# A change to a kernel

A Trainium2 kernel in raw Bass. Each change is traced through the code before it is run; then its result is given, and at the end why.

## The inputs

From the reference program:

~~~python
D_MODEL = 1024
BATCH = 1
SEQ = 128
DEPTH = 2
DEC_BATCH = 1
DEC_SEQ = 128
PAST_LEN = 128
GRID_W = 64
N_EVEN = (DEPTH + 1) // 2
N_ODD = DEPTH // 2
A_WIDTH = D_MODEL // 2
A_HEAD = 64
A_HEADS = A_WIDTH // A_HEAD
DECAY_LORA = 64
ICLR_LORA = 64
GATE_LORA = 128
GN_EPS = 64e-5
B_WIDTH = D_MODEL - A_WIDTH
CONV_W = 31
A_COLS = 3 * A_WIDTH + 2 * DECAY_LORA + 2 * ICLR_LORA + GATE_LORA
A_SPLITS = (A_WIDTH, 2 * A_WIDTH, 3 * A_WIDTH, 3 * A_WIDTH + 2 * DECAY_LORA,
            3 * A_WIDTH + 2 * DECAY_LORA + 2 * ICLR_LORA)
EVEN_IN = A_COLS + 2 * B_WIDTH
C_HEAD = 64
C_HEADS = D_MODEL // (2 * C_HEAD)
C_INNER = C_HEADS * 2 * C_HEAD
ROPE_BASE = 10000.0
RMS_EPS = 1e-5
N_GROUPS = 4
EXPERTS_PER_GROUP = 8
N_EXPERTS = N_GROUPS * EXPERTS_PER_GROUP
TOP_K_INNER = 2
EXPERT_FF = 256
LN_EPS = 1e-5
DEEPNORM_ALPHA = (2 * DEPTH) ** 0.25
DEEPNORM_BETA = (8 * DEPTH) ** -0.25
F32 = jnp.float32
kernel_name = 'hybrid_rwkv7_conformer_diffattn_hmoe_dit_step'
~~~

The reference program's inputs, by name, type and shape:

~~~text
x_prompt: float32 [1, 128, 1024]
x_sample: float32 [1, 128, 1024]
state_wkv: float32 [1, 1, 2, 8, 64, 64]
cache_k: float32 [1, 1, 128, 8, 128]
cache_v: float32 [1, 1, 128, 8, 128]
c: float32 [1, 1024]
c_ctx: float32 [1024]
mod_w: float32 [2, 1024, 6144]
mod_b: float32 [2, 6144]
ln1_g: float32 [2, 1024]
ln1_b: float32 [2, 1024]
ln2_g: float32 [2, 1024]
ln2_b: float32 [2, 1024]
ev_in_w: float32 [1, 1024, 2944]
ev_pw_b: float32 [1, 1024]
ev_ts_mu: float32 [1, 1920]
ev_w0: float32 [1, 2, 512]
ev_w_up: float32 [1, 2, 64, 512]
ev_a0: float32 [1, 2, 512]
ev_a_up: float32 [1, 2, 64, 512]
ev_g_up: float32 [1, 128, 512]
ev_k_k: float32 [1, 512]
ev_k_a: float32 [1, 512]
ev_r_k: float32 [1, 8, 64]
ev_gn_g: float32 [1, 512]
ev_gn_b: float32 [1, 512]
ev_dw_w: float32 [1, 31, 512]
ev_dw_b: float32 [1, 512]
ev_cln_g: float32 [1, 512]
ev_cln_b: float32 [1, 512]
ev_out_w: float32 [1, 1024, 1024]
od_in_w: float32 [1, 1024, 3072]
od_lq1: float32 [1, 64]
od_lk1: float32 [1, 64]
od_lq2: float32 [1, 64]
od_lk2: float32 [1, 64]
od_subln_g: float32 [1, 128]
od_out_w: float32 [1, 1024, 1024]
rg_w: float32 [2, 1024, 4]
rg_b: float32 [2, 4]
re_w: float32 [2, 1024, 32]
re_b: float32 [2, 32]
ffn_w_gate: float32 [2, 32, 1024, 256]
ffn_w_up: float32 [2, 32, 1024, 256]
ffn_w_down: float32 [2, 32, 256, 1024]
~~~

## The kernel

This version passes the check below. Parts that the changes do not touch are left out, as marked.

~~~python
from contextlib import ExitStack
import numpy as np
import concourse.bass as bass
from concourse import mybir
F32 = mybir.dt.float32
I32 = mybir.dt.int32
ALU = mybir.AluOpType
ACT = mybir.ActivationFunctionType
AX = mybir.AxisListType.X
P = 128
D = 1024
KT = D // P
T = 128
NS = 2
H = 8
HD = 64
AW = 512
AT = AW // P
CONV_W = 31
PADC = CONV_W // 2
GN_EPS = 64e-5
LN_EPS = 1e-5
RMS_EPS = 1e-5
ALPHA = 4 ** 0.25
NG, EPG = 4, 8
NE = NG * EPG
FF = 256
CH = 64
GRID_W = 64
ROPE_BASE = 10000.0
LAM_INIT = 0.8 - 0.6 * float(np.exp(-0.3))
E_HALF = float(np.exp(-0.5))
WD, AD, GD = 12, 13, 14
TILES = [WD, AD, GD] + [4, 5, 6, 7] + [0, 1, 2, 3] + [8, 9, 10, 11]
for _t in range(AT):
    TILES += [15 + _t, 19 + _t]
NPA = 15
V_MU, V_PW, V_A0, V_KK, V_KA, V_RK, V_DB, V_DW = 0, 15, 23, 31, 35, 39, 43, 47
NVEC = V_DW + CONV_W * AT
C_ID, C_SU, C_SL, C_UI, C_LI = 0, 128, 256, 384, 512
C_CUM, C_BLK, C_HSEL, C_IOTA, C_ONE = 640, 770, 898, 930, 1058
C_SEL, C_G4 = 1186, 1442
NCST = C_G4 + 64
# ... lines 44 to 64 left out
def rope_tables():
    nf = HD // 4
    inv = ROPE_BASE ** (-np.arange(nf, dtype=np.float64) / nf)
    tok = np.arange(T)
    pos = np.stack([tok // GRID_W, tok % GRID_W], 1)
    ang = pos[:, :, None] * inv[None, None, :]
    return np.stack([np.cos(ang), np.sin(ang)], 1).reshape(T, 4 * nf).astype(np.float32)
class Banks:
    def __init__(self, ps, banks, filled, drained):
        self.ps, self.banks, self.filled, self.drained = ps, banks, filled, drained
        self.no, self.by, self.nth, self.order = {}, {}, {}, []
        self.count = {e: 0 for e in drained}
        self.seen = {}
    def add(self, key, by):
        assert key not in self.no, key
        self.no[key] = len(self.order)
        self.order.append(key)
        self.by[key] = by
        self.count[by] += 1
        self.nth[key] = self.count[by]
    def bank(self, key):
        return self.ps[:, self.banks[self.no[key] % len(self.banks)], :]
    def wait_free(self, pe, key):
        n = self.no[key] - len(self.banks)
        if n >= 0:
            old = self.order[n]
            pe.wait_ge(self.drained[self.by[old]], self.nth[old])
    def wait_filled(self, eng, key):
        eng.wait_ge(self.filled, self.no[key] + 1)
    def drained_by(self, ins, key):
        by = self.by[key]
        self.seen[by] = self.seen.get(by, 0) + 1
        assert self.seen[by] == self.nth[key], key
        ins.then_inc(self.drained[by], 1)
    def wait_drained(self, eng, key):
        eng.wait_ge(self.drained[self.by[key]], self.nth[key])
def copy3(eng, BK, key, hT, s, k0):
    BK.wait_filled(eng, key)
    dst = hT[:, k0:k0 + 4, s * T:(s + 1) * T]
    src = BK.bank(key).rearrange("p (k n) -> p k n", k=4)
    if BK.by[key] == "act":
        BK.drained_by(eng.activation(dst, src, ACT.Copy), key)
    else:
        BK.drained_by(eng.tensor_copy(dst, src), key)
class Steps:
    def __init__(self, eng, sem):
        self.eng, self.sem, self.n = eng, sem, 0
    def inc(self, ins):
        self.n += 1
        ins.then_inc(self.sem, 1)
        return self.n
    def wait(self, n=None):
        self.eng.wait_ge(self.sem, self.n if n is None else n)
    def link(self, ins):
        self.inc(ins)
        self.wait()
ARENA = 53110
def build(nc, a, o, dbg=None):
    ctx = ExitStack()
    sems = {}
    def S(name):
        if name not in sems:
            sems[name] = ctx.enter_context(nc.semaphore(name))
        return sems[name]
    arena = ctx.enter_context(nc.sbuf_tensor("arena", [P, ARENA], F32))
    meta = ctx.enter_context(nc.sbuf_tensor("meta", [1, 2, 48], I32))
    ps = ctx.enter_context(nc.psum_tensor("ps", [P, 8, 512], F32))
    top = [0]
    def region(n):
        at = top[0]
        top[0] += n
        assert top[0] <= ARENA, top[0]
        return at
    def view(at, n, pattern=None, **sizes):
        v = arena[:, at:at + n]
        return v.rearrange(pattern, **sizes) if pattern else v
# ... lines 141 to 160 left out
    SCR = ARENA - scr
    def sv(at, n, pattern=None, **sizes):
        assert at + n <= SCR, (at + n, SCR)
        return view(scr + at, n, pattern, **sizes)
    ident = cst[:, C_ID:C_ID + P]
    SU, SL = cst[:, C_SU:C_SU + P], cst[:, C_SL:C_SL + P]
    UI, LI = cst[:, C_UI:C_UI + P], cst[:, C_LI:C_LI + P]
# ... lines 168 to 171 left out
    BK = Banks(ps, [0, 1, 2, 3, 4, 5], filled, {"act": S("drained_act"), "dve": S("drained_dve")})
    chunks = []
    def chunk(name, src, cols, last):
        chunks.append((name, src, cols, last))
# ... lines 176 to 198 left out
    def slot(name):
        i = at_chunk[name]
        cols = chunks[i][2]
        return ring[:, i % 3, 0:8 * cols].rearrange("p (k n) -> p k n", k=KT)
    def wait_chunk(pe, name):
        i = at_chunk[name]
        pe.wait_ge(ring_ld[i % 3], 16 * (i // 3 + 1))
    def load_chunk(sp, i):
        name, src, cols, _ = chunks[i]
        if i >= 3:
            BK.wait_filled(sp, chunks[i - 3][3])
        sp.dma_start(ring[:, i % 3, 0:8 * cols], src).then_inc(ring_ld[i % 3], 16)
    def plan_mod(l, c):
        BK.add(("mod", l, c), "dve")
    def plan_fold(l, c):
        if c // 2 in (2, 5):
            BK.add(("gate", l, c), "act")
        elif c % 2:
            BK.add(("modT", l, c // 2), "dve")
    def gate_slot(l, part):
        return {(0, 2): 0, (0, 5): 1, (1, 2): 2, (1, 5): 3}[(l, part)]
# ... lines 220 to 226 left out
    PROJECTION = (pa(*range(11)) + [("w", 0, 0), ("w", 0, 1)] + pa(11) + [("w", 1, 0), ("w", 1, 1)] + pa(12)
                  + [("ss", 0), ("ss", 1)] + pa(13) + [("a", 0, 0), ("a", 0, 1)] + pa(14) + [("a", 1, 0), ("a", 1, 1)]
                  + [("pb", 0)] + cum(0) + [("pb", 1)] + cum(1) + [("V", 0), ("V", 1), ("pb", 2), ("pb", 3), ("bonus",)])
    for key in PROJECTION:
        BK.add(key, {"pb": "dve", "w": "dve", "ss": "dve", "bonus": "dve"}.get(key[0], "act"))
    PAIRS = [(s, z) for s in range(NS) for z in range(2)]
    LEVELS = 7
    slots = [(s, z, j) for (s, z) in PAIRS for j in range(LEVELS - 2)]
    rest = [(0, c) for c in range(4, 12)] + [(1, c) for c in range(12)]
    mod_after = dict(zip(slots, rest))
    fold_in = {(s, z, j + 1): lc for (s, z, j), lc in mod_after.items()}
    for (s, z) in PAIRS:
        for i in range(4):
            for g in range(2):
                BK.add(("gram", s, z, g, i), "dve")
        for g in range(2):
            BK.add(("L", s, z, g, 0), "dve")
        for g in range(2):
            BK.add(("B", s, z, g), "act")
        for j in range(LEVELS):
            for g in range(2):
                BK.add(("X", s, z, g, j), "dve")
                if j < LEVELS - 1:
                    BK.add(("L", s, z, g, j + 1), "act")
                    BK.add(("LT", s, z, g, j + 1), "dve")
                if g == 0 and (s, z, j) in fold_in:
                    plan_fold(*fold_in[(s, z, j)])
            if (s, z, j) in mod_after:
                plan_mod(*mod_after[(s, z, j)])
        if s == 0:
            for g in range(2):
                BK.add(("fT", z, g), "act")
                BK.add(("st", z, g), "act")
        if z == 1:
            BK.add(("g", s), "dve")
    for s in range(NS):
        BK.add(("cT", s), "dve")
    for s in range(NS):
        for n in range(2):
            BK.add(("gbc", 0, 0, s, n), "act")
    for s in range(NS):
        for h2 in range(2):
            BK.add(("oT", 0, s, h2), "act" if h2 == 0 else "dve")
    def plan_mix(l):
        for s in range(NS):
            for n in range(2):
                BK.add(("mix", l, s, n), "dve")
# ... lines 274 to 318 left out
    MOD_ORDER = [(k[1], k[2]) for k in BK.order if k[0] == "mod"]
    MODS = [("mod", l, c) for l, c in MOD_ORDER]
    assert MODS == [n for n, *_ in chunks if n[0] == "mod"]
    OPS = sv(0, 8192, "p (z t s c n) -> p z t s c n", z=2, t=AT, s=NS, c=4)
# ... lines 323 to 329 left out
    PA = sv(PA_at, 3840, "p (t n) -> p t n", t=NPA)
    K_, R_, V_ = PA[:, 3:7, :], PA[:, 7:11, :], PA[:, 11:15, :]
    cln = sv(PA_at + 768, 1024, "p (g n) -> p g n", g=2)
    gnp = sv(PA_at + 1792, 1024, "p (g n) -> p g n", g=2)
    fint = view(gbc_at + 1024, 1024, "p (t c n) -> p t c n", t=AT, c=2)
    finq = sv(PA_at + 2816, 1024, "p (g t c n) -> p g t c n", g=2, t=AT, c=2)
    OB = sv(12032, 1024, "p (s n) -> p s n", s=NS)
    VT = sv(13056, 1024, "p (s n) -> p s n", s=NS)
    PRE = 14080
    FG = sv(PRE, 4128, "p (f z t s n) -> p f z t s n", f=2, z=2, t=AT, s=NS)
    Ab = sv(PRE + 4128, 2048, "p (z t n) -> p z t n", z=2, t=AT)
    KZ = sv(PRE + 6176, 2048, "p (z t n) -> p z t n", z=2, t=AT)
    KK = sv(PRE + 8224, 1024, "p (t n) -> p t n", t=AT)
    MAT = sv(PRE, 4096, "p (g i c n) -> p g i c n", g=2, i=4, c=4)
    LS = sv(PRE + 4096, 2048, "p (g b i n) -> p g b i n", g=2, b=2, i=4)
    LT = sv(PRE + 6144, 2048, "p (g b i n) -> p g b i n", g=2, b=2, i=4)
    XS = sv(PRE + 8192, 1024, "p (g b n) -> p g b n", g=2, b=2)
    S0 = sv(PRE + 9248, 512, "p (z t n) -> p z t n", z=2, t=AT)
    STS = sv(PRE + 9760, 512, "p (b n) -> p b n", b=2)
    w0b = view(gbc_at, 1024, "p (z n) -> p z n", z=2)
    CONV = view(gbc_at, 1024, "p (t n) -> p t n", t=AT)
    prod = view(gbc_at + 1024, 1024, "p (t n) -> p t n", t=AT)
    yb, tb = view(gbc_at + 1024, 512), view(gbc_at + 1536, 512)
# ... lines 353 to 357 left out
    st8 = small[:, 64:112]
    bns = small[:, 112:144]
    lns = small[:, 144:160]
    zl = sv(0, 2048, "p (s n) -> p s n", s=NS)
    QKV = sv(0, 6144, "p (s n) -> p s n", s=NS)
    QR = sv(6144, 2048, "p (q n) -> p q n", q=2)
    rt = sv(8192, 2048, "p (q n) -> p q n", q=4)
    QT = sv(10240, 2048, "p (s h n) -> p s h n", s=NS, h=H)
    KTp = sv(12288, 1024, "p (h n) -> p h n", h=H)
    KTs = sv(13312, 2048, "p (h n) -> p h n", h=H)
    CV = sv(15360, 1024)
    CK = sv(16384, 1024)
    PB = sv(17408, 2048, "p (b z m n) -> p b z m n", b=2, z=2, m=2)
    AB = sv(19456, 1024, "p (b m n) -> p b m n", b=2, m=2)
    ATb = sv(20480, 1024, "p (b n) -> p b n", b=2)
    OO = sv(21504, 2048, "p (s n) -> p s n", s=NS)
# ... lines 374 to 380 left out
    EW = sv(0, 4 * 6144, "p (b n) -> p b n", b=4)
    er = ring_at
    def ev(at, n, pattern=None, **sizes):
        assert at + n <= 8192
        return view(er + at, n, pattern, **sizes)
# ... lines 386 to 400 left out
    def norm_no(l, w, s):
        return (l * 2 + w) * 2 + s
    def bias_dma(eng, n):
        l, c = MOD_ORDER[n]
        eng.dma_start(mbias[0:2, n % 3, :], a["mod_b"][l:l + 1, c * 512:(c + 1) * 512].partition_broadcast(2))\
            .then_inc(S(f"ld_mbias{n % 3}" if n >= 3 else "ld_mbias_first"), 16)
# ... lines 407 to 434 left out
            def step(n, it, u):
                expert = [sp.value_load(meta[0:1, l, bass.ds(it * 4 + (2 * u + c + 4), 1)],
                                        min_val=0, max_val=NE - 1) for c in range(2)]
                for part, (lo, hi), done, each in (("gate_up", (0, 4096), "gu_done", 1), ("down", (4096, 6144), "down", 2)):
                    sp.wait_ge(S(f"{done}{l}"), (it * 2 + (u + 1)) * each)
                    for c in range(2):
                        sp.dma_start(EW[:, 2 * u + c, lo:hi],
                                     a["w_exp"][l, bass.ds(expert[c], 1), :, lo:hi].rearrange("e p n -> p (e n)"))\
                            .then_inc(S(f"{part}_loaded{l}_{u}"), 16)
# ... lines 444 to 455 left out
    def _(pool):
        def bias_load(n):
            BK.wait_drained(pool, MODS[n - 3])
            bias_dma(pool, n)
# ... lines 460 to 467 left out
        BK.wait_filled(pool, ("V", 1))
        pool.dma_start(cln, a["ev_cln"].partition_broadcast(P)).then_inc(S("ld_cln"), 16)
        pool.dma_start(gnp, a["ev_gn"].partition_broadcast(P)).then_inc(S("ld_gn"), 16)
        states = 0
# ... lines 472 to 480 left out
        def ln_load(l, w):
            n = l * 2 + w
            if n == 0:
                pool.wait_ge(S("conv"), CONV_W * AT)
                BK.wait_drained(pool, ("g", 1))
            else:
                pool.wait_ge(S("x_new"), 2 * n)
            pool.dma_start(lnp, a["ln"][n].partition_broadcast(P)).then_inc(S("ld_ln"), 16)
# ... lines 489 to 508 left out
    def _(pe):
        def mod(l, c):
            key = ("mod", l, c)
            wait_chunk(pe, key)
            BK.wait_free(pe, key)
            w, bank = slot(key), BK.bank(key)
            for k in range(KT):
                q = 32 * (k % 4)
                mm = pe.matmul(bank[q:q + 32, :], cond[:, k, :], w[:, k, :], start=(k < 4), stop=(k >= 4),
                               skip_group_check=True)
            mm.then_inc(filled, 1)
        def fold(l, c):
            part, half = c // 2, c % 2
            pick = cst[:, C_SEL:C_SEL + 2 * P:P]
            if part in (2, 5):
                key = ("gate", l, c)
                BK.wait_free(pe, key)
                BK.wait_drained(pe, ("mod", l, c))
                q = 32 * gate_slot(l, part)
                pe.matmul(BK.bank(key)[q:q + 2, :], pick, rowbuf[:, half * 512:half * 512 + 512], start=True, stop=True)\
                    .then_inc(filled, 1)
            elif half:
                key = ("modT", l, part)
                BK.wait_free(pe, key)
                BK.wait_drained(pe, ("mod", l, c))
                for k in range(KT):
                    mm = pe.matmul(BK.bank(key)[:, 2 * k:2 * k + 2], rowbuf[:, k * P:(k + 1) * P], pick,
                                   start=True, stop=True)
                mm.then_inc(filled, 1)
        def transposes(key, tiles, wait=None):
            BK.wait_free(pe, key)
            bank = BK.bank(key)
            for n, t in enumerate(tiles):
                mm = pe.transpose(bank[:, n * P:(n + 1) * P], t, ident)
            mm.then_inc(filled, 1)
        def x_transposes(tag):
            for s in range(NS):
                for h2 in range(2):
                    transposes(("xT", tag, s, h2), [x[:, s, (4 * h2 + n) * P:(4 * h2 + n + 1) * P] for n in range(4)])
        def wait_hT(tag):
            for h2 in range(2):
                BK.wait_drained(pe, ("xT", tag, 1, h2))
        def gate_rows(l, w):
            part = 2 if w == 0 else 5
            for s in range(NS):
                for n in range(2):
                    key = ("gbc", l, w, s, n)
                    BK.wait_free(pe, key)
                    if s == 0:
                        BK.wait_drained(pe, ("gate", l, 2 * part + n))
                    q = 32 * gate_slot(l, part)
                    pe.matmul(BK.bank(key), cst[q:q + 2, C_SEL + s * P:C_SEL + (s + 1) * P],
                              gaterow[q:q + 2, n * 512:(n + 1) * 512],
                              start=True, stop=True).then_inc(filled, 1)
# ... lines 563 to 632 left out
        for (s, z) in PAIRS:
# ... lines 634 to 646 left out
            for i in range(4):
                for g in range(2):
# ... lines 649 to 651 left out
                    if i == 3:
                        mm.then_inc(filled, 1)
            if s == 0 and z == 0:
                BK.wait_drained(pe, ("V", 1))
            if s == 1 and z == 0:
                pe.wait_ge(S("s0"), 1)
            for g in range(2):
# ... lines 659 to 668 left out
            for j in range(LEVELS):
                for g in range(2):
# ... lines 671 to 683 left out
                    if j < LEVELS - 1:
# ... lines 685 to 693 left out
                        BK.wait_free(pe, key)
                        for i in range(4):
                            mm = pe.matmul(BK.bank(key)[:, i * P:(i + 1) * P], LS[:, g, j % 2, i, :], lt[i],
                                           start=True, stop=True)
                        mm.then_inc(filled, 1)
                    if g == 0 and (s, z, j) in fold_in:
                        fold(*fold_in[(s, z, j)])
                if (s, z, j) in mod_after:
                    mod(*mod_after[(s, z, j)])
            for g in range(2):
                BK.wait_drained(pe, ("X", s, z, g, LEVELS - 1))
                if s == 1 and (z or g):
                    pe.wait_ge(S("y_even"), z + 1) if g else pe.wait_ge(S("y_done"), 3)
                for i in range(4):
                    h, t, b = 2 * i + g, i, 64 * g
                    dst = ps[:, 6 + s, h * HD:(h + 1) * HD]
                    pe.matmul(dst, MAT[:, g, i, 1, :], XS[:, g, LEVELS % 2, i * HD:(i + 1) * HD],
                              start=(z == 0 and h == 0), stop=False, skip_group_check=True)
                    mm = pe.matmul(dst, MAT[:, g, i, 3, :], VT[:, s, h * HD:(h + 1) * HD],
                                   start=False, stop=(s == 0 and z == 1), skip_group_check=True)
                    if s == 1:
                        mm = pe.matmul(dst, OPS[b:b + 64, z, t, s, 1, :], S0[b:b + 64, z, t, :],
                                       start=False, stop=(z == 1), skip_group_check=True)
                if s == 1 and g == 0:
                    mm.then_inc(S("y_even"), 1)
            mm.then_inc(S("y_done"), 1)
# ... lines 720 to 736 left out
                                  start=True, stop=False)
                        mm = pe.matmul(dst, VT[:, s, h * HD:(h + 1) * HD], finq[:, g, i, 1, :],
                                       start=False, stop=True)
                    mm.then_inc(filled, 1)
            if z == 1:
                key = ("g", s)
                BK.wait_free(pe, key)
                pe.wait_ge(S("lora"), 2)
                pe.matmul(BK.bank(key), PA[:, 2, s * T:(s + 1) * T], gup, start=True, stop=True).then_inc(filled, 1)
        for s in range(NS):
            pe.wait_ge(S("conv"), CONV_W * AT)
            transposes(("cT", s), [CONV[:, t, s * T:(s + 1) * T] for t in range(AT)])
        gate_rows(0, 0)
        for s in range(NS):
            for h2 in range(2):
                pe.wait_ge(S("mixed_a" if h2 == 0 else "mixed_b"), s + 1)
                src = VT if h2 == 0 else OB
                transposes(("oT", 0, s, h2), [src[:, s, t * P:(t + 1) * P] for t in range(AT)])
        project_out(0)
        def moe(l):
            for s in range(NS):
# ... lines 758 to 775 left out
            bank, OH = BK.bank(key), rt_[:, R_OH:R_OH + 64]
            pe.matmul(bank[:, 0:32], SU, OH[:, 0:32], start=True, stop=True)
            pe.matmul(bank[:, 32:64], SU, OH[:, 32:64], start=True, stop=False)
            pe.matmul(bank[:, 32:64], ones, OH[:, 0:32], start=False, stop=True)
            pe.matmul(bank[0:32, 64:65], OH[:, 0:32], ones[:, 0:1], start=True, stop=False)
# ... lines 781 to 784 left out
            bank, nb = BK.bank(key), rt_[0:32, R_NB:R_NB + P]
            pe.matmul(bank[:, 0:32], nb, SU[0:32, 0:32], start=True, stop=True)
            pe.matmul(bank[:, 32:33], nb, ones[0:32, 0:1], start=True, stop=True)
            pe.matmul(bank[0:32, 64:65], UI[0:32, 0:32], nb[:, 0:1], start=True, stop=True).then_inc(filled, 1)
            key = ("eid", l)
            BK.wait_free(pe, key)
# ... lines 791 to 803 left out
            def gather(n):
                pe.wait_ge(S(f"selected{l}"), n + 1)
                for k in range(KT):
                    for s in range(NS):
                        mm = pe.matmul(ps[:, 4 + k // 4, (k % 4) * P:(k % 4 + 1) * P], hb[:, s, k * P:(k + 1) * P],
                                       sel[:, s, :], start=(s == 0), stop=(s == 1))
                    if k % 4 == 3:
                        mm.then_inc(S(f"gathered{l}"), 1)
            def scatter(n, u, last=False):
                pe.wait_ge(S(f"y_read{l}"), n + 2)
                pe.wait_ge(S(f"y_read_dve{l}"), n + 2)
                for s in range(NS):
                    for half in range(2):
                        mm = pe.matmul(ps[:, 2 * s + half, :], tT[u][:, (2 + s) * P:(3 + s) * P],
                                       ysb[:, half * 512:(half + 1) * 512], start=False, stop=last,
                                       skip_group_check=True)
                return mm
# ... lines 821 to 866 left out
        def project_in(s, c):
            key = ("qkv", s, c)
            wait_chunk(pe, ("odin", c))
            BK.wait_free(pe, key)
            for k in range(KT):
                mm = pe.matmul(BK.bank(key), hT[:, k, s * T:(s + 1) * T], slot(("odin", c))[:, k, :],
                               start=(k == 0), stop=(k == KT - 1))
            mm.then_inc(filled, 1)
# ... lines 875 to 936 left out
    def _(act):
        A = nc.scalar.activation
        own = Steps(act, S("act_steps"))
        def take(key):
            BK.wait_filled(act, key)
            return BK.bank(key)
        def copy(key, out, n=512):
            BK.drained_by(A(out, take(key)[:, 0:n], ACT.Copy), key)
        def modulated(key, s, k0, l, part):
            bank = take(key)
            BK.wait_drained(act, ("modT", l, part + 1))
            for n in range(4):
                k = k0 + n
                ins = A(hT[:, k, s * T:(s + 1) * T], bank[:, n * P:(n + 1) * P], ACT.Identity,
                        bias=modT[:, l, part, k, s:s + 1], scale=modT[:, l, part + 1, k, s:s + 1])
            BK.drained_by(ins, key)
        def rsqrt(out, src, ready, n, done):
            act.wait_ge(S(ready), n)
            own.link(A(out, src, ACT.Ln))
            A(out, out, ACT.Exp, scale=-0.5).then_inc(S(done), 1)
        def gate_row(l, c):
            part, half = c // 2, c % 2
            if part in (2, 5):
                key, q = ("gate", l, c), 32 * gate_slot(l, part)
                BK.drained_by(A(gaterow[q:q + 2, half * 512:half * 512 + 512], take(key)[q:q + 2, :], ACT.Copy), key)
        def gate_rows(l, w):
            for s in range(NS):
                for n in range(2):
                    if s == 0 and n == 0 and w == 0 and l == 0:
                        act.wait_ge(S("convT"), 2)
                        act.wait_ge(S("mixed_a"), 2)
                    copy(("gbc", l, w, s, n), gbc[:, s, n * 512:(n + 1) * 512])
        act.wait_ge(S("ld_cond"), 16)
        A(condw[:, 0:16], condw[:, 32:48], ACT.Exp, scale=-1.0).then_inc(S("cond_exp"), 1)
        for s in range(NS):
            modulated(("xT", "m0", s, 0), s, 0, 0, 0)
        act.wait_ge(S("zeroed"), 1)
        act.wait_ge(S("vecs"), 1)
        def projected(i):
# ... lines 976 to 979 left out
            A(raw[:, i % 4, :, 1:129], bank[:, 0:256].rearrange("p (s n) -> p s n", s=NS), ACT.Copy)\
                .then_inc(S("act_raw"), 1)
            BK.drained_by(A(PA[:, i, :], bank[:, 0:256], ACT.Copy, scale=nvec[:, TILES[i]:TILES[i] + 1]), key)
            if i == 4:
                act.wait_ge(S("shifted"), 1)
                A(PA[:, 0, :], PA[:, 0, :], ACT.Exp, scale=-2.0).then_inc(S("lora_exp"), 1)
                act.wait_ge(S("shifted"), 3)
                A(PA[:, 2, :], PA[:, 2, :], ACT.Exp, scale=-1.0).then_inc(S("lora_exp"), 1)
            if i == 10:
                act.wait_ge(S("kk"), 1)
                A(sq, KK.rearrange("p t n -> p (t n)"), ACT.Square).then_inc(S("sq"), 1)
        def halved(t):
            bank = take(("pb", t))
            if t >= 2:
                BK.wait_drained(act, ("pb", t - 2))
            A(eg[:, t % 2, :], bank[:, 256:512], ACT.Exp, bias=nvec[:, 38 + 4 + t:39 + 4 + t], scale=-1.0)\
                .then_inc(S("eg"), 1)
        def decay(s, z):
            BK.wait_drained(act, ("w", s, z))
            A(lw[:, s, z, :], lw[:, s, z, :], ACT.Exp, scale=-1.0).then_inc(S("lw_exp"), 1)
        def key_norms():
            BK.wait_drained(act, ("ss", 1))
            own.link(A(sq, sq, ACT.Ln, scale=float(2 ** 32)))
            A(sq, sq, ACT.Exp, scale=-0.5).then_inc(S("rs"), 1)
        def learning_rate(z, tp):
            bank = take(("a", z, tp))
            for t2 in range(2):
                t = 2 * tp + t2
                ins = A(Ab[:, z, t, :], bank[:, t2 * 256:t2 * 256 + 256], ACT.Exp,
                        bias=nvec[:, 30 + 4 * z + t:31 + 4 * z + t], scale=-1.0)
            BK.drained_by(ins, ("a", z, tp))
        def decays(z, t):
            bank = take(("cum", z, t))
            act.wait_ge(S("centres"), z * AT + t + 1)
            for s in range(NS):
                own.inc(A(FG[:, 0, z, t, s, :], bank[:, s * 130:s * 130 + 129], ACT.Exp, bias=cb[:, 0, z, t, s:s + 1]))
                ins = A(FG[:, 1, z, t, s, :], bank[:, s * 130:s * 130 + 129], ACT.Exp,
                        bias=cb[:, 1, z, t, s:s + 1], scale=-1.0)
                if s == 0:
                    own.inc(ins)
            BK.drained_by(ins, ("cum", z, t))
# ... lines 1021 to 1042 left out
            halved(t)
        for (s, z) in PAIRS:
            for g in range(2):
                copy(("B", s, z, g), XS[:, g, 0, :], 256)
            for j in range(LEVELS - 1):
                for g in range(2):
                    copy(("L", s, z, g, j + 1), LS[:, g, (j + 1) % 2].rearrange("p i n -> p (i n)"))
                    if g == 0 and (s, z, j) in fold_in:
                        gate_row(*fold_in[(s, z, j)])
            if s == 0:
                for g in range(2):
                    copy(("fT", z, g), finq[:, g].rearrange("p t c n -> p (t c n)"))
                    key = ("st", z, g)
                    bank = take(key)
                    if z == 1:
                        act.wait_ge(S("state_out"), 16 * (g + 1)) if g == 1 else act.wait_ge(S("state_out"), 16)
                    if z == 1 and g == 0:
                        act.wait_ge(S("state_out"), 32)
                    BK.drained_by(A(STS[0:HD, g, :], bank[0:HD, 0:256], ACT.Copy), key)
            if z == 1:
                rsqrt(st8[:, 16:24], st8[:, 8:16], "gn_var", s + 1, "gn_rstd")
        for s in range(NS):
            rsqrt(st8[:, 32 + s:33 + s], st8[:, 34 + s:35 + s], "cln_var", s + 1, "cln_rstd")
            act.wait_ge(S("cln_y"), s + 1)
            A(tb, tb, ACT.Exp, scale=-1.0).then_inc(S("cln_exp"), 1)
        def norm_rsqrt(l, w, s):
            n = norm_no(l, w, s)
            rsqrt(lns[:, 8 + s:9 + s], lns[:, 4 + s:5 + s], "ln_var", n + 1, "ln_rstd")
        gate_rows(0, 0)
        for s in range(NS):
            copy3(act, BK, ("oT", 0, s, 0), hT, s, 0)
        def moe(l):
            norm_rsqrt(l, 0, 0)
            for h2 in range(2):
# ... lines 1077 to 1081 left out
            act.wait_ge(S("routed1"), l + 1)
            A(rt_[:, R_EX:R_EX + 8], rt_[:, R_EX:R_EX + 8], ACT.Exp).then_inc(S("route_exp"), 1)
            for h2 in range(2):
                copy(("hb", l, 1, h2), hb[:, 1, h2 * 512:(h2 + 1) * 512])
            act.wait_ge(S("routed2"), l + 1)
            A(rt_[:, R_S + 16:R_S + 18], rt_[:, R_S + 16:R_S + 18], ACT.Exp).then_inc(S("route_exp"), 1)
            gate_rows(l, 1)
            act.wait_ge(S(f"meta{l}"), 1)
# ... lines 1090 to 1092 left out
            def gathered(n):
                act.wait_ge(S(f"gathered{l}"), n * 2 + 1)
                A(xg[:, 0:4, :].rearrange("p k n -> p (k n)"), ps[:, 4, :], ACT.Copy).then_inc(S(f"xg_act{l}"), 1)
            gathered(0)
            def step(n, it, u):
                act.wait_ge(S(f"gu_done{l}"), n + 3)
                A(hid[:, 0, :], ps[:, 6, 0:256], ACT.Exp, scale=-1.0).then_inc(S(f"gate_exp{l}"), 1)
                gathered(n + 1)
                act.wait_ge(S(f"turned{l}"), n + 1)
                A(tT[u], ps[:, 7, :], ACT.Copy).then_inc(S(f"tT{l}"), 1)
                act.wait_ge(S(f"down{l}"), n * 2 + 5)
                A(ysb[:, 0:512], ps[:, 4, :], ACT.Copy).then_inc(S(f"y_read{l}"), 1)
# ... lines 1105 to 1121 left out
        act.wait_ge(S("lam_dot"), 1)
        A(lam[:, 2:4], lam[:, 0:2], ACT.Exp).then_inc(S("lam_exp"), 1)
        def keys_out(key, dst):
            BK.drained_by(A(dst, take(key).rearrange("p (h n) -> p h n", h=4), ACT.Copy), key)
# ... lines 1126 to 1133 left out
        for n in range(len(PAIRS1) + 1):
            if n < len(PAIRS1):
                s, hp = PAIRS1[n]
                nk = T * (s + 1)
                for z in range(2):
# ... lines 1139 to 1142 left out
                    for m in range(2):
                        ins = A(PB[:, n % 2, z, m, 0:nk], bank[:, m * 256:m * 256 + nk], ACT.Exp,
                                bias=sm1[:, n % 4, 4 + 2 * z + m:5 + 2 * z + m], scale=HD ** -0.5,
                                accum_out=sm1[:, n % 4, 8 + 2 * z + m:9 + 2 * z + m])
                        if m == 0:
# ... lines 1148 to 1162 left out
    def _(dve):
        V = nc.vector
        TT, TS, STT = V.tensor_tensor, V.tensor_scalar, V.scalar_tensor_tensor
        own = Steps(dve, S("dve_steps"))
        mods = [0]
        def take(key):
            BK.wait_filled(dve, key)
            return BK.bank(key)
        def sig(ins, name):
            ins.then_inc(S(name), 1)
        def mod(l, c):
            n = mods[0]
            mods[0] += 1
            part, half = c // 2, c % 2
            bank = take(("mod", l, c))
            if n < 3:
                dve.wait_ge(S("ld_mbias_first"), 48)
            else:
                dve.wait_ge(S(f"ld_mbias{n % 3}"), 16 * (n // 3))
            dst = rowbuf[:, half * 512:half * 512 + 512]
            BK.drained_by(TT(dst, bank, mbias[:, n % 3, :], ALU.add), ("mod", l, c))
        def fold(l, c):
            part = c // 2
            if c % 2 and part not in (2, 5):
                key = ("modT", l, part)
                src = take(key)[:, 0:16]
                dst = modT[:, l, part].rearrange("p k s -> p (k s)")
                BK.drained_by(TS(dst, src, 1.0 if part in (1, 4) else 0.0, None, ALU.add), key)
        def modulated(key, s, k0, l, part):
            bank = take(key)
            BK.wait_drained(dve, ("modT", l, part + 1))
            for n in range(4):
                k = k0 + n
                ins = TS(hT[:, k, s * T:(s + 1) * T], bank[:, n * P:(n + 1) * P], modT[:, l, part + 1, k, s:s + 1],
                         modT[:, l, part, k, s:s + 1], ALU.mult, ALU.add)
            BK.drained_by(ins, key)
# ... lines 1199 to 1269 left out
        def gated(t):
            bank = take(("pb", t))
            dve.wait_ge(S("eg"), t + 1)
            e = eg[:, t % 2, :]
            own.link(TS(e, e, 1.0, None, ALU.add))
            own.link(V.reciprocal(e, e))
            dve.wait_ge(S("zeroed"), 2)
            ins = STT(glu[:, t, :, PADC:PADC + T], bank[:, 0:256].rearrange("p (s n) -> p s n", s=NS),
                      vec[:, V_PW + t:V_PW + t + 1], e.rearrange("p (s n) -> p s n", s=NS), ALU.add, ALU.mult)
            BK.drained_by(ins, ("pb", t))
        def add_w0(s, z):
            BK.drained_by(TT(lw[:, s, z, :], take(("w", s, z)), w0b[:, z, :], ALU.add), ("w", s, z))
        def decay(n):
            s, z = n // 2, n % 2
            dve.wait_ge(S("lw_exp"), n + 1)
            own.link(TS(lw[:, s, z, :], lw[:, s, z, :], 1.0, None, ALU.add))
            sig(V.reciprocal(lw[:, s, z, :], lw[:, s, z, :]), "sigw")
        def learning_rate(z):
            BK.wait_drained(dve, ("a", z, 1))
            az = Ab[:, z].rearrange("p t n -> p (t n)")
            own.link(TS(az, az, 1.0, None, ALU.add))
            own.link(V.reciprocal(az, az))
        def centres(z):
            for t in range(AT):
                bank = take(("cum", z, t))
                mid = bank[:, 0:260].rearrange("p (s n) -> p s n", s=NS)[:, :, 64:65].rearrange("p s n -> p (s n)")
                own.inc(TS(cb[:, 0, z, t, :], mid, -1.0, None, ALU.mult))
                sig(TS(cb[:, 1, z, t, :], mid, 1.0, None, ALU.mult), "centres")
        flat = lambda v: v.rearrange("p t n -> p (t n)")
        def keys(z):
            for t in range(AT):
                own.inc(TS(KZ[:, z, t, :], Ab[:, z, t, :], vec[:, V_KA + t:V_KA + t + 1], nvec[:, 46 + t:47 + t],
                           ALU.mult, ALU.add))
            own.wait()
            own.inc(TT(flat(KZ[:, z]), flat(KZ[:, z]), flat(K_), ALU.mult))
            own.link(STT(flat(Ab[:, z]), flat(KK), -1.0, flat(Ab[:, z]), ALU.mult, ALU.mult))
# ... lines 1306 to 1317 left out
        for tp in range(2):
            bank = take(("ss", tp))
            if tp == 0:
                BK.wait_filled(dve, ("ss", 1))
            BK.drained_by(TS(sq[:, tp * 512:(tp + 1) * 512], bank, 1e-24, None, ALU.max), ("ss", tp))
        shifted(13)
        decay(3)
# ... lines 1325 to 1367 left out
        taps = [0]
        def conv(n):
            for _ in range(n):
                if taps[0] == CONV_W * AT:
                    return
                j, t = divmod(taps[0], AT)
                src, w = glu[:, t, :, j:j + T], vec[:, V_DW + j * AT + t:V_DW + j * AT + t + 1]
                out = CONV[:, t, :].rearrange("p (s n) -> p s n", s=NS)
                if j == 0:
                    ins = TS(out, src, w, vec[:, V_DB + t:V_DB + t + 1], ALU.mult, ALU.add)
                else:
                    dve.wait_ge(S("conv"), taps[0] - AT + 1)
                    ins = STT(out, src, w, out, ALU.mult, ALU.add)
                sig(ins, "conv")
                taps[0] += 1
        def group_norm(s):
            dve.wait_ge(S("y_done"), 2 * s + 2)
            BK.wait_filled(dve, ("fT", 1, 1))
            y3 = ps[:, 6 + s, :].rearrange("p (h n) -> p h n", h=H)
            yb3, tb3 = yb.rearrange("p (h n) -> p h n", h=H), tb.rearrange("p (h n) -> p h n", h=H)
            bc = lambda v: v.rearrange("p (h o) -> p h o", o=1).broadcast_to([P, H, HD])
            own.link(V.tensor_reduce(st8[:, 0:8], y3, AX, ALU.add))
            own.link(TS(st8[:, 0:8], st8[:, 0:8], 1.0 / HD, None, ALU.mult))
            own.link(TT(yb3, y3, bc(st8[:, 0:8]), ALU.subtract))
            own.link(TT(tb, yb, yb, ALU.mult))
            own.link(V.tensor_reduce(st8[:, 24:32], tb3, AX, ALU.add))
            sig(TS(st8[:, 8:16], st8[:, 24:32], 1.0 / HD, GN_EPS, ALU.mult, ALU.add), "gn_var")
            dve.wait_ge(S("gn_rstd"), s + 1)
            own.link(TT(yb3, yb3, bc(st8[:, 16:24]), ALU.mult))
            dve.wait_ge(S("ld_gn"), 16)
            own.inc(TT(yb, yb, gnp[:, 0, :], ALU.mult))
            own.link(TT(tb3, VT[:, s, :].rearrange("p (h n) -> p h n", h=H), bc(bon[:, s * 8:s * 8 + 8]), ALU.mult))
            own.link(TT(yb, yb, gnp[:, 1, :], ALU.add))
            own.link(TT(yb, yb, tb, ALU.add))
            bank = take(("g", s))
            BK.drained_by(TT(yb, yb, bank, ALU.mult), ("g", s))
            BK.wait_drained(dve, ("g", s))
            sig(V.tensor_copy(VT[:, s, :], yb), "mixed_a")
        mask_f = [[SU, UI], [SL, LI]]
        for (s, z) in PAIRS:
            m = cst[:, C_SU:C_SU + 512].rearrange("p (c n) -> p c n", c=4)[:, z::2, :]
            m = m.rearrange("p (o c) n -> p o c n", o=1).broadcast_to([P, 2, 2, P])
            for i in range(4):
                for g in range(2):
                    bank = take(("gram", s, z, g, i))
                    BK.drained_by(TT(MAT[:, g, i].rearrange("p (b c) n -> p b c n", b=2),
                                     bank.rearrange("p (b c n) -> p b c n", b=2, c=2), m, ALU.mult),
                                  ("gram", s, z, g, i))
            m = (SL if z == 0 else SU).rearrange("p (o n) -> p o n", o=1).broadcast_to([P, 4, P])
            for g in range(2):
                BK.drained_by(TT(LS[:, g, 0], take(("L", s, z, g, 0)).rearrange("p (i n) -> p i n", i=4), m, ALU.mult),
                              ("L", s, z, g, 0))
            for j in range(LEVELS):
                for g in range(2):
# ... lines 1422 to 1426 left out
                        BK.wait_drained(dve, ("X", s, z, g, j - 1))
                    BK.drained_by(TT(XS[:, g, (j + 1) % 2, :], bank[:, 0:256], XS[:, g, j % 2, :], ALU.add), key)
                    if j < LEVELS - 1:
                        key = ("LT", s, z, g, j + 1)
                        BK.drained_by(V.tensor_copy(LT[:, g, (j + 1) % 2].rearrange("p i n -> p (i n)"), take(key)), key)
                    if g == 0 and (s, z, j) in fold_in:
                        fold(*fold_in[(s, z, j)])
                if (s, z, j) in mod_after:
                    mod(*mod_after[(s, z, j)])
                conv(5)
            if s == 0:
                if z == 1:
                    BK.wait_filled(dve, ("fT", 0, 1))
                for t in range(AT):
                    for c in range(2):
                        ins = TS(fint[:, t, c, :], OPS[:, z, t, 0, 2 + c, :], fsc[:, z, t, 0:1], None, ALU.mult)
                        if (t, c) != (AT - 1, 1):
                            own.inc(ins)
                sig(ins, "fin")
            if z == 1:
                if s == 1:
                    conv(CONV_W * AT)
                group_norm(s)
        dve.wait_ge(S("ld_cln"), 16)
        for s in range(NS):
            bank = take(("cT", s))
            own.link(V.bn_stats(bns[:, 12:18], bank))
            own.link(V.bn_aggr(st8[:, 36:38], bns[:, 12:18].rearrange("p (n c) -> p n c", c=6)))
            sig(TS(st8[:, 34 + s:35 + s], st8[:, 37:38], LN_EPS, None, ALU.add), "cln_var")
            dve.wait_ge(S("cln_rstd"), s + 1)
            BK.drained_by(TS(yb, bank, st8[:, 36:37], st8[:, 32 + s:33 + s], ALU.subtract, ALU.mult), ("cT", s))
            BK.wait_drained(dve, ("cT", s))
            own.link(TT(yb, yb, cln[:, 0, :], ALU.mult))
            own.link(TT(yb, yb, cln[:, 1, :], ALU.add))
            sig(TS(tb, yb, -80.0, None, ALU.max), "cln_y")
            dve.wait_ge(S("cln_exp"), s + 1)
            own.link(TS(tb, tb, 1.0, None, ALU.add))
            own.link(V.reciprocal(tb, tb))
            sig(TT(OB[:, s, :], yb, tb, ALU.mult), "mixed_b")
            dve.wait_ge(S("mixed_b"), s + 1)
            sig(TS(st8[:, 40:41], st8[:, 36:37], 1.0, None, ALU.mult), "convT")
        for s in range(NS):
            copy3(dve, BK, ("oT", 0, s, 1), hT, s, 4)
        for s in range(NS):
            layer_norm(0, 0, s, zl, lambda half: take(("mix", 0, s, half)))
        def moe(l):
            rv = lambda at, n, pattern=None, **z: (rt_[:, at:at + n].rearrange(pattern, **z) if pattern else rt_[:, at:at + n])
            lg = rv(R_LG, 72, "p (s n) -> p s n", s=NS)
            dve.wait_ge(S("ld_rb"), 16 * (l + 1))
            for s in range(NS):
# ... lines 1477 to 1484 left out
            def first_max(v, n, best, onehot, at_iota):
                own.link(V.tensor_reduce(two(best), v, AX, ALU.max))
                own.link(TT(onehot, v, bc2(best, n), ALU.is_equal))
                own.link(STT(onehot, onehot, -1000.0, row(at_iota, n), ALU.mult, ALU.add))
                own.link(V.tensor_reduce(two(30), onehot, AX, ALU.min))
                own.link(TS(two(30), two(30), 1000.0, None, ALU.add))
                own.link(TT(onehot, row(at_iota, n), bc2(30, n), ALU.is_equal))
            ohg = rv(R_OHG, 8, "p (s n) -> p s n", s=NS)
            ex = rv(R_EX, 8, "p (s n) -> p s n", s=NS)
            first_max(lg[:, :, 0:4], 4, 0, ohg, C_G4)
            sig(TT(ex, lg[:, :, 0:4], bc2(0, 4), ALU.subtract), "routed1")
            t4 = rv(R_T4, 64)
            for s in range(NS):
# ... lines 1498 to 1508 left out
            first_max(ein, 8, 4, o2, C_G4 + 4)
            sig(TT(two(16), two(4), two(2), ALU.subtract), "routed2")
            P1, P2 = rv(R_P1, 64), rv(R_P2, 64)
            for dst, oh in ((P1, o1), (P2, o2)):
# ... lines 1513 to 1521 left out
            own.link(V.tensor_reduce(two(20), ex, AX, ALU.add))
            own.link(V.reciprocal(two(22), two(20)))
            own.link(TS(two(24), two(16), 1.0, None, ALU.add))
            own.link(V.reciprocal(two(26), two(24)))
            own.link(TT(two(26), two(26), two(22), ALU.mult))
            own.link(TT(two(28), two(26), two(16), ALU.mult))
# ... lines 1528 to 1547 left out
            for pick, oh in ((0, P1), (1, P2)):
                own.link(TT(rv(R_T, 64), oh, slot_of, ALU.mult))
                own.link(V.tensor_reduce(sc[:, 42 + 2 * pick:44 + 2 * pick], rv(R_T, 64, "p (s n) -> p s n", s=NS), AX, ALU.add))
            own.inc(TS(sc[0:1, 46:47], sc[0:1, 40:41], 2.5, None, ALU.subtract))
            own.link(TS(rt_[0:1, R_T + 16:R_T + 36], cst[0:1, C_G4 + 12:C_G4 + 52:2], sc[0:1, 40:41], None, ALU.is_lt))
            own.inc(V.tensor_reduce(sc[0:1, 51:52], rt_[0:1, R_T + 16:R_T + 36], AX, ALU.add))
# ... lines 1554 to 1566 left out
            def chained(m, ins):
                ins.then_inc(loop, 1)
                dve.wait_ge(loop, m)
            def choose(n, m):
                for s in range(NS):
                    TS(sel[:, s, :], iota, sc[:, 42 + s:43 + s], None, ALU.is_equal).then_inc(loop, 1)
                dve.wait_ge(loop, m + 2)
                for s in range(NS):
                    ins = STT(sel[:, s, :], iota, sc[:, 44 + s:45 + s], sel[:, s, :], ALU.is_equal, ALU.add)
                    if s == 0:
                        ins.then_inc(loop, 1)
                ins.then_inc(S(f"selected{l}"), 1)
                dve.wait_ge(loop, m + 3)
                dve.wait_ge(S(f"selected{l}"), n + 1)
            def gates(n, m):
                for s in range(NS):
                    TS(gsel[:, 0, s, :], iota, sc[:, 42 + s:43 + s], sc[:, 26 + s:27 + s], ALU.is_equal, ALU.mult)\
                        .then_inc(loop, 1)
                    TS(gsel[:, 1, s, :], iota, sc[:, 44 + s:45 + s], sc[:, 28 + s:29 + s], ALU.is_equal, ALU.mult)\
                        .then_inc(loop, 1)
                dve.wait_ge(loop, m + 4)
                TT(gsel[:, 0, :, :], gsel[:, 0, :, :], gsel[:, 1, :, :], ALU.add).then_inc(S(f"gates{l}"), 1)
                chained(m + 5, TS(sc[:, 42:46], sc[:, 42:46], float(P), None, ALU.subtract))
                dve.wait_ge(S(f"gates{l}"), n + 1)
            def gathered(n):
                dve.wait_ge(S(f"gathered{l}"), n * 2 + 2)
                V.tensor_copy(xg[:, 4:8, :].rearrange("p k n -> p (k n)"), ps[:, 5, :]).then_inc(S(f"xg_dve{l}"), 1)
# ... lines 1594 to 1599 left out
            def step(n, it, u):
                dve.wait_ge(S(f"gate_exp{l}"), n + 1)
                V.tensor_scalar(hid[:, 0, :], hid[:, 0, :], 1.0, None, ALU.add).then_inc(S(f"dve_hid{l}"), 1)
                dve.wait_ge(S(f"dve_hid{l}"), n * 3 + 1)
                V.reciprocal(hid[:, 0, :], hid[:, 0, :]).then_inc(S(f"dve_hid{l}"), 1)
                dve.wait_ge(S(f"dve_hid{l}"), n * 3 + 2)
                TT(hid[:, 0, :], hid[:, 0, :], ps[:, 6, 0:256], ALU.mult).then_inc(S(f"dve_hid{l}"), 1)
# ... lines 1607 to 1632 left out
        def halves(v):
            v = v.rearrange("p (h a b f) -> p h a b f", h=16, a=2, b=2)
            return v[:, :, :, 0, :], v[:, :, :, 1, :]
# ... lines 1636 to 1699 left out
def kernel(**inputs):
# ... lines 1701 to 1739 left out
    ins = {k[3:]: nc.dram_tensor(k, v.shape, F32, kind="ExternalInput").ap() for k, v in arrays.items()}
    o = {k: nc.dram_tensor(f"out_{k}", v, F32, kind="ExternalOutput").ap() for k, v in outs.items()}
# ... lines 1742 to 1747 left out
~~~

## The check

Each version is built for the chip and then run in the instruction-level simulator with its race detector on. The run must end, and the outputs must be finite and agree with the reference within bounds. A version can fail by a data race, a semaphore race, a deadlock, NaN or inf, wrong values, a read of memory that it has not written, or a refusal by the build. The simulator fills memory that was never written with NaN and refuses most reads of bytes that still belong to an earlier tile.

## Change 1, to the kernel above

~~~diff
--- before.py
+++ after.py
@@ -234,6 +234,8 @@
     slots = [(s, z, j) for (s, z) in PAIRS for j in range(LEVELS - 2)]
     rest = [(0, c) for c in range(4, 12)] + [(1, c) for c in range(12)]
     mod_after = dict(zip(slots, rest))
+    conv_out = {(1, 1, 0): 0, (1, 1, 1): 1}
+    TAPS = 6
     fold_in = {(s, z, j + 1): lc for (s, z, j), lc in mod_after.items()}
     for (s, z) in PAIRS:
         for i in range(4):
@@ -253,14 +255,14 @@
                     plan_fold(*fold_in[(s, z, j)])
             if (s, z, j) in mod_after:
                 plan_mod(*mod_after[(s, z, j)])
+            if (s, z, j) in conv_out:
+                BK.add(("cT", conv_out[(s, z, j)]), "dve")
         if s == 0:
             for g in range(2):
                 BK.add(("fT", z, g), "act")
                 BK.add(("st", z, g), "act")
         if z == 1:
             BK.add(("g", s), "dve")
-    for s in range(NS):
-        BK.add(("cT", s), "dve")
     for s in range(NS):
         for n in range(2):
             BK.add(("gbc", 0, 0, s, n), "act")
@@ -700,6 +702,10 @@
                         fold(*fold_in[(s, z, j)])
                 if (s, z, j) in mod_after:
                     mod(*mod_after[(s, z, j)])
+                if (s, z, j) in conv_out:
+                    c = conv_out[(s, z, j)]
+                    pe.wait_ge(S("conv"), CONV_W * AT)
+                    transposes(("cT", c), [CONV[:, t, c * T:(c + 1) * T] for t in range(AT)])
             for g in range(2):
                 BK.wait_drained(pe, ("X", s, z, g, LEVELS - 1))
                 if s == 1 and (z or g):
@@ -743,9 +749,6 @@
                 BK.wait_free(pe, key)
                 pe.wait_ge(S("lora"), 2)
                 pe.matmul(BK.bank(key), PA[:, 2, s * T:(s + 1) * T], gup, start=True, stop=True).then_inc(filled, 1)
-        for s in range(NS):
-            pe.wait_ge(S("conv"), CONV_W * AT)
-            transposes(("cT", s), [CONV[:, t, s * T:(s + 1) * T] for t in range(AT)])
         gate_rows(0, 0)
         for s in range(NS):
             for h2 in range(2):
@@ -1049,6 +1052,11 @@
                     copy(("L", s, z, g, j + 1), LS[:, g, (j + 1) % 2].rearrange("p i n -> p (i n)"))
                     if g == 0 and (s, z, j) in fold_in:
                         gate_row(*fold_in[(s, z, j)])
+                if (s, z) == (1, 1) and j in (1, 2):
+                    rsqrt(st8[:, 31 + j:32 + j], st8[:, 33 + j:34 + j], "cln_var", j, "cln_rstd")
+                if (s, z) == (1, 1) and j in (2, 3):
+                    act.wait_ge(S("cln_y"), j - 1)
+                    A(tb, tb, ACT.Exp, scale=-1.0).then_inc(S("cln_exp"), 1)
             if s == 0:
                 for g in range(2):
                     copy(("fT", z, g), finq[:, g].rearrange("p t c n -> p (t c n)"))
@@ -1061,10 +1069,6 @@
                     BK.drained_by(A(STS[0:HD, g, :], bank[0:HD, 0:256], ACT.Copy), key)
             if z == 1:
                 rsqrt(st8[:, 16:24], st8[:, 8:16], "gn_var", s + 1, "gn_rstd")
-        for s in range(NS):
-            rsqrt(st8[:, 32 + s:33 + s], st8[:, 34 + s:35 + s], "cln_var", s + 1, "cln_rstd")
-            act.wait_ge(S("cln_y"), s + 1)
-            A(tb, tb, ACT.Exp, scale=-1.0).then_inc(S("cln_exp"), 1)
         def norm_rsqrt(l, w, s):
             n = norm_no(l, w, s)
             rsqrt(lns[:, 8 + s:9 + s], lns[:, 4 + s:5 + s], "ln_var", n + 1, "ln_rstd")
@@ -1403,7 +1407,27 @@
             BK.drained_by(TT(yb, yb, bank, ALU.mult), ("g", s))
             BK.wait_drained(dve, ("g", s))
             sig(V.tensor_copy(VT[:, s, :], yb), "mixed_a")
-        mask_f = [[SU, UI], [SL, LI]]
+        def cln_stats(s):
+            bank = take(("cT", s))
+            own.link(V.bn_stats(bns[:, 12:18], bank))
+            own.link(V.bn_aggr(st8[:, 36 + 2 * s:38 + 2 * s], bns[:, 12:18].rearrange("p (n c) -> p n c", c=6)))
+            sig(TS(st8[:, 34 + s:35 + s], st8[:, 37 + 2 * s:38 + 2 * s], LN_EPS, None, ALU.add), "cln_var")
+            BK.drained_by(V.tensor_copy(OB[:, s, :], bank), ("cT", s))
+        def cln_norm(s):
+            y = OB[:, s, :]
+            dve.wait_ge(S("ld_cln"), 16)
+            dve.wait_ge(S("cln_rstd"), s + 1)
+            BK.wait_drained(dve, ("cT", s))
+            own.link(TS(y, y, st8[:, 36 + 2 * s:37 + 2 * s], st8[:, 32 + s:33 + s], ALU.subtract, ALU.mult))
+            own.link(TT(y, y, cln[:, 0, :], ALU.mult))
+            own.link(TT(y, y, cln[:, 1, :], ALU.add))
+            sig(TS(tb, y, -80.0, None, ALU.max), "cln_y")
+        def cln_silu(s):
+            dve.wait_ge(S("cln_exp"), s + 1)
+            own.link(TS(tb, tb, 1.0, None, ALU.add))
+            own.link(V.reciprocal(tb, tb))
+            sig(TT(OB[:, s, :], OB[:, s, :], tb, ALU.mult), "mixed_b")
+            dve.wait_ge(S("mixed_b"), s + 1)
         for (s, z) in PAIRS:
             m = cst[:, C_SU:C_SU + 512].rearrange("p (c n) -> p c n", c=4)[:, z::2, :]
             m = m.rearrange("p (o c) n -> p o c n", o=1).broadcast_to([P, 2, 2, P])
@@ -1433,7 +1457,15 @@
                         fold(*fold_in[(s, z, j)])
                 if (s, z, j) in mod_after:
                     mod(*mod_after[(s, z, j)])
-                conv(5)
+                if (s, z, j) in conv_out:
+                    cln_stats(conv_out[(s, z, j)])
+                if (s, z) == (1, 1) and j in (2, 3):
+                    if j == 3:
+                        cln_silu(0)
+                    cln_norm(j - 2)
+                if (s, z, j) == (1, 1, 4):
+                    cln_silu(1)
+                conv(TAPS)
             if s == 0:
                 if z == 1:
                     BK.wait_filled(dve, ("fT", 0, 1))
@@ -1444,27 +1476,7 @@
                             own.inc(ins)
                 sig(ins, "fin")
             if z == 1:
-                if s == 1:
-                    conv(CONV_W * AT)
                 group_norm(s)
-        dve.wait_ge(S("ld_cln"), 16)
-        for s in range(NS):
-            bank = take(("cT", s))
-            own.link(V.bn_stats(bns[:, 12:18], bank))
-            own.link(V.bn_aggr(st8[:, 36:38], bns[:, 12:18].rearrange("p (n c) -> p n c", c=6)))
-            sig(TS(st8[:, 34 + s:35 + s], st8[:, 37:38], LN_EPS, None, ALU.add), "cln_var")
-            dve.wait_ge(S("cln_rstd"), s + 1)
-            BK.drained_by(TS(yb, bank, st8[:, 36:37], st8[:, 32 + s:33 + s], ALU.subtract, ALU.mult), ("cT", s))
-            BK.wait_drained(dve, ("cT", s))
-            own.link(TT(yb, yb, cln[:, 0, :], ALU.mult))
-            own.link(TT(yb, yb, cln[:, 1, :], ALU.add))
-            sig(TS(tb, yb, -80.0, None, ALU.max), "cln_y")
-            dve.wait_ge(S("cln_exp"), s + 1)
-            own.link(TS(tb, tb, 1.0, None, ALU.add))
-            own.link(V.reciprocal(tb, tb))
-            sig(TT(OB[:, s, :], yb, tb, ALU.mult), "mixed_b")
-            dve.wait_ge(S("mixed_b"), s + 1)
-            sig(TS(st8[:, 40:41], st8[:, 36:37], 1.0, None, ALU.mult), "convT")
         for s in range(NS):
             copy3(dve, BK, ("oT", 0, s, 1), hT, s, 4)
         for s in range(NS):
~~~

### Trace

1. The hunks, in order.
 - Planner: adds `conv_out = {(1,1,0): 0, (1,1,1): 1}` and `TAPS = 6`.
 - Bank order: keys `("cT", 0)` and `("cT", 1)` move from after the pair loop to after the `mod` key of levels 0 and 1 of pair (1,1).
 - PE level loop: gains the `conv` wait and the two groups of transposes. The PE block after the pair loop goes away.
 - ACT level loop: gains `rsqrt` on `st8` columns 32 to 35 at j = 1, 2 and the `tb` Exp at j = 2, 3. The ACT block after the pairs goes away.
 - DVE: `mask_f` is removed and `cln_stats`, `cln_norm`, `cln_silu` are added, using `OB`, `tb`, `bns`, `st8` 32 to 39, `cln_var`, `cln_y`, `mixed_b`.
 - DVE level loop: calls the three, and `conv(5)` becomes `conv(TAPS)`.
 - DVE tail: the final `conv(CONV_W * AT)` and the whole convolution norm block go away, including its last line, a `TS` that signals `"convT"`.

2. Are all the taps issued before `cln_stats(0)` needs them? `CONV_W * AT` is 31 × 4 = 124. `conv` is called once per level, 7 times per pair. Before pair (1,1) it has been called 21 times, which gives 126 chances, and it returns at 124. So `conv` reaches 124 before DVE begins pair (1,1), and PE's `pe.wait_ge(S("conv"), CONV_W * AT)` at (1,1,0) can be met. Five taps would have given 105, hence the change to 6.

3. Does the bank order match each queue? The plan for (1,1,0) is X g0, L g0, LT g0, fold keys, the g1 keys, then `mod`, then `cT 0`. There are 20 slots and 8 + 12 = 20 entries in `rest`, so (1,1,0) and (1,1,1) both have a `mod`. PE calls `mod` and then `transposes`. DVE calls `mod` and then `cln_stats`, whose `drained_by` comes after the `mod` drain. The assertion `self.seen[by] == self.nth[key]` therefore holds for both `cT` keys.

4. Can the new ACT and DVE handshake lock up? `cln_var` reaches 1 at DVE level 0 and 2 at level 1. ACT waits for 1 at j = 1 and 2 at j = 2, and signals `cln_rstd`. DVE needs `cln_rstd` 1 at j = 2 and then signals `cln_y` 1, which ACT awaits at j = 2 after its second `rsqrt`. That `rsqrt` depends on level 1 only. ACT signals `cln_exp` 1; DVE consumes it at j = 3 in `cln_silu(0)`, then `cln_norm(1)` gives `cln_y` 2, awaited by ACT at j = 3. `cln_silu(1)` at j = 4 meets `cln_exp` 2. ACT's L copies at each level precede its waits there, and DVE's X and LT drains precede its calls. No cycle among these.

5. Is `tb` safe now that it is used inside pair (1,1)? `tb` lies at `gbc_at + 1536`, inside `fint` (`gbc_at + 1024`, 1024 long). `fint` is last read by PE for `("fT", 1, 1)`, and `group_norm(0)` does `BK.wait_filled(dve, ("fT", 1, 1))` before touching `yb` or `tb`. That precedes pair (1,1) on DVE. Between the two halves, `cln_silu(0)` ends with `dve.wait_ge(S("mixed_b"), s + 1)`, so its read of `tb` is complete before `cln_norm(1)` writes it. `group_norm(1)` likewise follows the wait on `mixed_b` 2.

6. The statistics: `st8` is 48 wide; means use columns 36 and 38, variances 37 and 39. `group_norm` uses 0 to 31. Each `bn_stats` and `bn_aggr` is linked, so the next DVE operation sees its result; the Trainium skill's page on VectorE says program order alone does not give that. The `tensor_copy` into `OB` carries the drain increment, and `cln_norm` does `BK.wait_drained(dve, ("cT", s))` before reading `OB`. The copy reads PSUM and writes SBUF in fp32, which VectorE may do. Whether another name shares `OB`'s bytes at 12032 earlier is in left-out lines; no printed view that is live in pair (1,1) and placed by a number covers 12032 to 13055.

7. `cln` is loaded once `("V", 1)` is filled, and `cln_norm` waits `ld_cln` for 16 before its first use. That closes at once.

8. What signals go with the removed DVE block? By `sig` it incremented `cln_var`, `cln_y`, `mixed_b` and `convT`. The first three are incremented by the new functions, twice each. For `convT`, the removed line was `sig(TS(st8[:, 40:41], st8[:, 36:37], 1.0, None, ALU.mult), "convT")`, once per s, so two in all. None of `cln_stats`, `cln_norm`, `cln_silu` names `convT`.

9. Is anything still waiting on `convT`? ACT's `gate_rows` has, for s = n = w = l = 0, `act.wait_ge(S("convT"), 2)` followed by `act.wait_ge(S("mixed_a"), 2)`. No hunk touches those lines, and `gate_rows(0, 0)` on ACT remains after the pair loop. The wait protects the `gbc` write over `CONV`, `yb` and `tb`. In the printed code the only increments of `convT` were the two removed. The required value 2 equals their number, which leaves no room for a needed third source among the left-out lines.

10. Consequence, followed through: `convT` stays at 0. ACT finishes pair (1,1) with its `gn_rstd` signal, enters `gate_rows(0, 0)` and stops at the first wait. `("gbc", 0, 0, 0, 0)` is never drained by ACT, nor is `("oT", 0, 0, 0)`. On PE, four `gbc` fills, then `oT`: the keys per bank recur every six, so the seventh key from the first `gbc` has to wait for ACT's drain of it. Keys run gbc ×4, oT ×4, so `("oT", 0, 1, 0)` stops PE. DVE can drain `("oT", 0, 0, 1)`, then waits for `("oT", 0, 1, 1)` to be filled, which PE never reaches. Nothing in this ring can release ACT.

11. Could an earlier fault be reported before that? The remaining new accesses are PE's reads of `CONV` (ordered by `conv` at 124), ACT's read of `st8` after `cln_var`, ACT's in-place Exp after `cln_y`, and PE's later reads of `OB` after `mixed_b`. Each has an increment on the producing instruction. `conv` taps no longer run while `CONV` is read, since 124 have been issued.

12. Weighing: the re-ordered work itself is consistent in banks, counts and buffers. The one certain fault is ACT's retained wait for `convT` ≥ 2 with no remaining increment in any printed line. It is met on every schedule, after the pair loop, and no printed access races before it. The forecast is a hang, found by the simulator stopping.

Verdict before the run: it deadlocks (chance of passing: 4 in 100).

### Result

The version deadlocked.

~~~text
DeadlockException: Deadlock detected!
simulate(): machine quiescent with 14 timeline(s) still parked — deadlock:
  The program has branches, so an instruction said to be still to come may never run.
  Core 0: ACT is stuck at I-4209 (EventSemaphore, just before kernel.py:947): convT (Sem204) is 0 and must be >= 2. Nothing found on this core adds to it.
  Core 0: PL is stuck at I-640 (DMACopy, kernel.py:494): filled (Sem100) is 302 and must be >= 308. PE I-2658 (Matmult, kernel.py:544) would add 1, but comes 3 instructions after I-2655, where PE is stuck; 105 more instructions would add to it.
  Core 0: PE is stuck at I-2655 (Matmult, kernel.py:544): drained_act (Sem101) is 103 and must be >= 104. ACT I-4210 (Activation, kernel.py:947) would add 1, but comes 1 instruction after I-4209, where ACT is stuck; 82 more instructions would add to it.
  Core 0: DVE is stuck at I-5754 (TensorCopy, kernel.py:108): filled (Sem100) is 302 and must be >= 304. PE I-2658 (Matmult, kernel.py:544) would add 1, but comes 3 instructions after I-2655, where PE is stuck
~~~

## Trying a fix

Steps 8 to 10 found this fault: ACT is stuck with `convT` at 0 where 2 is needed, and PE's `drained_act` 103 against 104 follows. Restoring one increment per s in `cln_silu` keeps the wait and also serves any left-out waiter.

~~~diff
--- before.py
+++ after.py
@@ -1429,4 +1429,5 @@
             sig(TT(OB[:, s, :], OB[:, s, :], tb, ALU.mult), "mixed_b")
             dve.wait_ge(S("mixed_b"), s + 1)
+            sig(TS(st8[:, 40:41], st8[:, 36 + 2 * s:37 + 2 * s], 1.0, None, ALU.mult), "convT")
         for (s, z) in PAIRS:
             m = cst[:, C_SU:C_SU + 512].rearrange("p (c n) -> p c n", c=4)[:, z::2, :]
~~~

`cln_silu` runs twice, so `convT` reaches 2 inside pair (1,1), before ACT enters `gate_rows(0, 0)`. Each increment follows DVE's waits for the `cT` fill and for `mixed_b`, so `gbc` may overwrite `CONV` and `tb`; `mixed_a` covers `yb`. Column 40 is written twice on DVE, as in the passing kernel, with linked work between. The remaining risk is a later race over left-out buffers, which the hang hid; it looks small. Chance of passing: 90 in 100.

The patched version passed the check.

The patched version passed in the simulator, so the wait for `convT` can be met; it was not run on a chip. The patch cures the fault and gives up no part of the change; it puts back two small DVE operations. One clause of the forecast is false: `convT` 2 does not free `tb` for `gbc`, because `group_norm(1)` writes and reads `tb` after it. The wait for `mixed_a` 2 covers `tb` as well as `yb`. By the code the wait adds no order: DVE signals `mixed_a` 2 after both `cT` fills and its `mixed_b` waits. Making ACT wait for `mixed_b` 2 is another place to mend.

## Why change 1 failed

The rule is that an awaited value needs its increments: an engine that waits for a count stops for good if the increments that are left cannot reach it. It comes from the code and the message. Before the change, DVE's block after the pairs signalled `convT` once for each s, behind its last use of `tb`, so ACT wrote `gbc` only then. The Trainium skill's page on debugging hangs lists unsatisfiable semaphore waits as a hang cause, so a chip would hang too (not run).

The trace in hindsight. The forecast was right and by the real cause. Steps 8 and 9 decided it, and step 10's chain holds. Recounted: 21 × 6 = 126 against 124, and 4 × 5 = 20 slots against 8 + 12. Step 3 has a false detail: it lists fold keys for (1,1,0), but `fold_in` holds only `(s, z, j + 1)`, levels 1 to 5, so level 0 has none; its conclusion on the order stands. Step 9's doubt about left-out sources of `convT` is settled by "Nothing found on this core adds to it". Step 5's last reader of `fint` and step 6's sharing of `OB` rested partly on left-out lines; the patched version, which keeps both accesses, passed in the simulator.

To carry over. When a change moves or deletes a block in a kernel with hand-placed semaphores, list every increment the block held and search the code that stays, on every engine, for waits on those names. Then count whether the increments that are left still reach each awaited value.
